# A change to a kernel

A Trainium2 kernel in raw Bass. Each change is traced through the code before it is run; then its result is given, and at the end why.

## The inputs

From the reference program:

~~~python
D_MODEL = 1024
BATCH = 1
SEQ = 512
DEPTH = 2
DEC_BATCH = 8
DEC_SEQ = 1
PAST_LEN = 1024
PAGE_SIZE = 128
ROPE_THETA = 10000.0
LN_EPS = 1e-5
NEG_INF = -1e30
ALPHA = (2 * DEPTH) ** 0.25
BETA = (8 * DEPTH) ** -0.25
N_EVEN = (DEPTH + 1) // 2
N_ODD = DEPTH // 2
WINDOW = 128
SWA_HEADS = 8
SWA_KV_HEADS = 2
SWA_HEAD_DIM = 64
SWA_GROUP = SWA_HEADS // SWA_KV_HEADS
RET_HEADS = 8
RET_DK = 64
RET_DV = 64
RET_CHUNK = 128
SWA_Q_W = SWA_HEADS * SWA_HEAD_DIM
SWA_KV_W = SWA_KV_HEADS * SWA_HEAD_DIM
RET_QK_W = RET_HEADS * RET_DK
RET_V_W = RET_HEADS * RET_DV
EVEN_SPLITS = (SWA_Q_W, SWA_KV_W, SWA_KV_W, RET_QK_W, RET_QK_W, RET_V_W, RET_V_W)
EVEN_IN_W = SWA_Q_W + 2 * SWA_KV_W + 2 * RET_QK_W + 2 * RET_V_W
EVEN_OUT_W = SWA_Q_W + RET_V_W
MLA_HEADS = 8
MLA_Q_RANK = 256
MLA_KV_RANK = 128
MLA_NOPE = 64
MLA_ROPE = 32
MLA_V = 64
MLA_IN_W = MLA_Q_RANK + MLA_KV_RANK + MLA_ROPE
MLA_ROW_W = MLA_KV_RANK + MLA_ROPE
Q_BLOCK = 128
N_MEM = 256
MEM_HEADS = 4
MOE_TOP_K = 2
~~~

The reference program's inputs, by name, type and shape:

~~~text
x_prompt: float32 [1, 512, 1024]
x_sample: float32 [8, 1, 1024]
mem_prompt: float32 [1, 256, 1024]
cache_swa_k: float32 [1, 8, 128, 2, 64]
cache_swa_v: float32 [1, 8, 128, 2, 64]
state_ret: float32 [1, 8, 8, 64, 64]
cache_mla: float32 [1, 80, 128, 160]
page_table: int32 [8, 8]
cache_mem_k: float32 [2, 8, 256, 4, 64]
cache_mem_v: float32 [2, 8, 256, 4, 64]
w_in_even: float32 [1, 1024, 2816]
swa_sink: float32 [1, 8]
ret_gn_g: float32 [1, 512]
ret_gn_b: float32 [1, 512]
w_out_even: float32 [1, 1024, 1024]
w_in_odd: float32 [1, 1024, 416]
mla_q_norm: float32 [1, 256]
mla_kv_norm: float32 [1, 128]
w_uq: float32 [1, 256, 768]
w_uk: float32 [1, 128, 8, 64]
w_uv: float32 [1, 128, 8, 64]
w_out_odd: float32 [1, 512, 1024]
w_mem_q: float32 [2, 1024, 256]
w_mem_k: float32 [2, 1024, 256]
w_mem_v: float32 [2, 1024, 256]
w_mem_o: float32 [2, 256, 1024]
moe_w_group: float32 [2, 1024, 4]
moe_b_group: float32 [2, 4]
moe_w_router: float32 [2, 1024, 16]
moe_b_router: float32 [2, 16]
moe_w_in: float32 [2, 16, 1024, 512]
moe_w_out: float32 [2, 16, 256, 1024]
ln_g: float32 [2, 3, 1024]
ln_b: float32 [2, 3, 1024]
~~~

## The kernel

This version passes the check below. Parts that the changes do not touch are left out, as marked.

~~~python
from contextlib import ExitStack
import numpy as np
import concourse.bass as bass
from concourse import mybir
F32 = mybir.dt.float32
I32 = mybir.dt.int32
U32 = mybir.dt.uint32
ALU = mybir.AluOpType
ACT = mybir.ActivationFunctionType
AX = mybir.AxisListType
P = 128
D = 1024
# ... lines 13 to 17 left out
NT = 5
# ... lines 19 to 108 left out
    before = np.arange(NE)[None, :] < np.arange(NE)[:, None]
# ... lines 110 to 116 left out
        "c_route": route, "c_zeros": np.zeros((P, D), f),
    }
SWA_BLOCKS = [(n, 4 * kv, 4, 128 if n == 0 else 256) for n in range(4) for kv in range(2)]
MEM_BLOCKS = [(n, 0, 4, 256) for n in range(4)]
MLA_BLOCKS = [(n, h, 2, 128 * (n + 1)) for n in range(4) for h in range(0, 8, 2)]
def sliding_steps(n):
    out = [("S", 0), ("S", 1), ("W", 0)]
    for i in range(n):
        out += [("T", i)] + ([("S", i + 2)] if i + 2 < n else []) + [("W", i + 1), ("O", i)]
    return out
def latent_steps(n):
    out = [("S", 0), ("S", 1), ("samples", 0)]
    for i in range(n):
        out += ([("S", i + 2)] if i + 2 < n else []) + [("T", i)] + ([("O", i - 1)] if i else [])
    return out + [("O", n - 1)]
SWA_WEAVE = [[("qr", 1)], [("qr", 2)], [("qr", 3)], [("kr", 0)], [("kr", 1)], [("kr", 2)], [("kr", 3)],
             [("vr", 0)], []]
SWA_SAMPLE = [("kwT",), ("vr", 1), ("swS",), ("g", 0), ("swT",), ("g", 1), ("vgs",), ("swO",)]
SWA_SAMPLE_ACT = [("kwT",), ("vr", 1), ("swS",), ("g", 0), ("swT",), ("g", 1), ("vgs",), ("raw",), ("swO",)]
RET_WEAVE = {("K", 0): [("memF", 0, 0), ("memF", 0, 1)], ("K", 1): [("mkv", 0, 0)], ("K", 2): [("mkv", 0, 1)], ("K", 3): [("mkT", 0)]}
def alone(i, t):
    return t == 2 and i % 3 == 1
def shared_before(i, t):
    return sum(not alone(n, t) for n in range(i))
def keys(text):
    return [tuple(int(w) if w.isdigit() else w for w in word.split(".")) for word in text.split()]
MEM_PE = [keys("""y.0 skT y.1 sU.0 sU.1 y.2 sU.2 sU.3 retG.3 x.0 x.1 sO x.2 sOt y.3 retG.4 mq.0 mq.1 S.0 x.3 mq.2 S.1 T.0 S.2
                  mq.3 O.0 T.1 S.3 T.2 y.4 kc.0 O.1 T.3 kc.1 O.2 x.4 mo.0 mq.4 mo.1 mqs mo.2 kc.2 ms kc.3 O.3 ms2 mo.3 mT xm.0 mO
                  xm.1 mOs xm.2 mo.4 lg.0 xm.3 lg.1 lg.2 xm.4 rt.0 rt.1 rt.2 lg.3 rt.4 rt.3"""),
          keys("""y.1 x.0 y.2 x.1 y.3 x.2 y.4 mq.0 mq.1 x.3 S.0 S.1 mq.2 mq.3 T.0 S.2 O.0 T.1 mo.0 T.2 x.4 O.1 O.2 mq.4 S.3
                  mo.1 mqs mo.2 kc.0 kc.1 T.3 kc.2 ms kc.3 O.3 ms2 mo.3 mT xm.0 mO xm.1 mOs xm.2 mo.4 lg.0 xm.3 lg.1 lg.2 xm.4 rt.0 rt.1
                  rt.2 lg.3 rt.4 rt.3""")]
MEM_DVE = [keys("""st.0 n.0 st.1 su.0 su.1 n.1 su.2 st.2 su.3 xa.0 n.2 xa.1 so ga.1 xa.2 qz g.4 ga.2 ga.0 st.3 n.3 mx.0 ga.3 sc.0
                   xa.3 mx.1 mx.2 sc.1 sc.2 mx.3 sc.3 st.4 n.4 xa.4 sm.0 sm.1 ga.4 sm.2 nm.0 nm.2 rm nm.1 rsc sm.3 xm.0 nm.3 xm.1
                   sm.4 hb nm.4 xm.3 xm.4"""),
           keys("""qz st.0 n.0 st.1 xa.0 n.1 ga.0 st.2 xa.1 n.2 ga.1 st.3 st.4 n.3 xa.2 n.4 ga.2 xa.3 mx.0 mx.1 ga.3 sc.0 sc.1
                   mx.2 sc.2 sm.0 xa.4 ga.4 nm.0 mx.3 sm.1 sc.3 sm.2 nm.1 nm.2 rm rsc sm.3 xm.0 nm.3 xm.1 sm.4 hb nm.4 xm.3 xm.4""")]
MEM_ACT = [keys("""kst qs tg.3 xa.0 xa.1 xa.2 tg.4 qm.0 qm.1 ex.0 qm.2 xa.3 tc.0 ex.1 ex.2 qm.3 oc.0 tc.1 ex.3 tc.2 kc.0 oc.1 tc.3
                   kc.1 oc.2 xa.4 qr qm.4 qw kc.2 kc.3 oc.3 rex mT mO xm.0 mOs xm.1 xm.2 lc.0 lc.1 lc.2 xm.3 xm.4 lc.3"""),
           keys("""xa.0 xa.1 qm.0 xa.2 qm.1 xa.3 ex.0 ex.1 qm.2 qm.3 tc.0 oc.0 ex.2 tc.1 tc.2 xa.4 oc.1 oc.2 qr ex.3 qm.4 qw kc.0
                   kc.1 tc.3 kc.2 kc.3 oc.3 rex mT mO xm.0 mOs xm.1 xm.2 lc.0 lc.1 lc.2 xm.3 xm.4 lc.3""")]
MEM_POOL = keys("""vm.0 vm.1 vm.2 vm.3 st.0 st.1 st.2 g.4 st.3 st.4 sm.0 sm.1 sm.2 sm.3 sm.4""")
def memory_job(l, name, *rest):
    norm_of = {"y": ("y", 3 * l), "x": ("xT", 3 * l), "mo": ("y", 3 * l + 1), "xm": ("xT", 3 * l + 1), "kc": ("kcT", l), "ms": ("msS", l),
               "S": ("memS", l), "T": ("memT", l), "O": ("memO", l), "mT": ("msT", l), "mO": ("msO", l)}
    if name in ("skT", "retG", "sU", "sO", "sOt"):
        return (name, *rest)
    if name == "rt":
        return (name, l)
    return (*norm_of.get(name, (name, l)), *rest)
PAGE_PE = keys("""pcT.0 pcT.1 pcT.2 pcT.3 pcT.4 pS.0 pcT.5 row.0 pcT.6 pcT.7 pS.1 row.1 pT.0 pTn.0 y.0 pT.1 pTn.1 pO.0 pO.1 pOt""")
PAGE_ACT = keys("""pcT.1 pcT.3 pcT.5 pcT.6 exp.0 exp.1 pT.0 pTn.0 pT.1 pTn.1 pO.0 pO.1""")
# ... lines 169 to 174 stand in the diff
def first_block(e):
    return CAP * e // P
def last_block(e):
    return (CAP * e + CAP - 1) // P
def block_order():
    out = [("X", 0), ("H", 0), ("X", 1)]
    for b in range(BLOCKS_M):
        out += [("H", b + 1)] if b + 1 < BLOCKS_M else []
        out += [("T", b)]
        out += [("X", b + 2)] if b + 2 < BLOCKS_M else []
        out += [("Y", b)]
    return out
LATENT_ACT = keys("""xT.0 sq.1 sq.2 mkV xT.1 sq.3 oin.0 xT.2 oin.1 xT.3 sq.4 oinT.0 oin.2 xT.4 oinT.1 oin.3 oinT.2 oin.4 ukT oinT.3 oinT.4
                       qn.1 qn.3 kn.1 qrT.0 vt.0 qrT.1 vt.1 qrT.2 qrT.3""")
LATENT_PE = [("xT", 2, 0), ("oin", 0), ("xT", 2, 1), ("oi2", 0), ("xT", 2, 2), ("oin", 1), ("xT", 2, 3), ("oinT", 0), ("oin", 2), ("xT", 2, 4), ("oinT", 1),
             ("oin", 3), ("oinT", 2), ("oin", 4), ("ukT",), ("qn", 0), ("oinT", 3), ("kn", 0), ("oinT", 4), ("qn", 1)]
LATENT_JOBS = [key for key in LATENT_PE if key[0] != "oi2" and key not in (("qn", 0), ("oinT", 3), ("kn", 0), ("oinT", 4), ("qn", 1))]
LATENT_JOBS += [("oinT", 3), ("qn", 0), ("oinT", 4), ("kn", 0), ("qn", 1)]
LATENT_QUERIES = keys("""qn.2 qn.3 qrope.0 kn.1 qrope.1 qrT.0 vt.0 qrope.2 qrT.1 vt.1 qrope.3 qrT.2 qrope.4 qrT.3""")
LATENT_GROUPS = [slice(0, P), slice(P, 2 * P), slice(2 * P, 3 * P), slice(3 * P, 416)]
LATENT_ROWS = {2: [0], 3: [1], 4: [2, 3, 4]}
LAST_TILES = [4, 0, 1, 2, 3]
LAST_ADDS = [(4, 0), (0, 0), (1, 0), (4, 1), (0, 1), (2, 0), (1, 1), (3, 0), (2, 1), (3, 1)]
LAST_DVE = [tuple(int(w) if w.isdigit() else w for w in word.split(".")) for word in
            "s.0 u.0 s.1 f.0 u.1 s.2 f.1 u.2 s.3 f.2 u.3 s.4 f.3 u.4 f.4".split()]
COMBINE_DVE = keys("""a.0 b.0 a.1 n.0 b.1 x.0 a.2 b.2 n.1 a.3 n.2 x.1 b.3 x.2 n.3 r.2 a.4 b.4 x.3 n.4 r.3 x.4 r.4""")
def psum_jobs():
    jobs = []
    jobs += [("xT", -1, t) for t in range(NT)]
    jobs += [("qa", j) for j in range(4)] + [("ka",), ("va",)]
    jobs += [("kaTok",), ("qr", 0)]
    for step, i in sliding_steps(len(SWA_BLOCKS)):
        jobs += SWA_WEAVE[i] if step == "W" else [("swa" + step, i)]
    jobs += SWA_SAMPLE
    for n in range(4):
        jobs += [("retS", n), ("retK", n)] + RET_WEAVE.get(("K", n), [])
        jobs += [("retO", n), ("retU", n)] + RET_WEAVE.get(("U", n), [])
        if n:
            jobs += [("retG", n - 1)]
    for l in range(DEPTH):
        if l == 1:
            jobs += [("mkv", 1, 0), ("mkv", 1, 1)] + LATENT_JOBS + LATENT_QUERIES
            for s, i in latent_steps(len(MLA_BLOCKS)):
                jobs += [("ql",), ("qrT", 4)] if s == "samples" else [("mla" + s, i)]
            jobs += [("pkT", 0), ("pkT", 1), ("pN",)] + [("y", 3, *key[1:]) if key[0] == "y" else key for key in PAGE_PE if key[0] != "row"]
            jobs += [("uv",)]
        jobs += [memory_job(l, *key) for key in MEM_PE[l] if key[0] not in ("ms2", "mqs", "mOs") and (key[0] != "rt" or key == ("rt", 0))]
        if l == 0:
            jobs += [("rank", 0), ("table", 0)]
        else:
            jobs += [("rank", 1), ("table", 1)]
        for s, b in block_order():
# ... lines 227 to 229 left out
def decoder_step(nc, io, outs):
# ... lines 231 to 292 left out
        before = held.setdefault(slot, [])
# ... lines 294 to 297 left out
    with ExitStack() as ctx:
# ... lines 299 to 302 left out
        PS = ctx.enter_context(nc.psum_tensor("PS", [P, 4, 1024], F32))
# ... lines 304 to 368 left out
        S = part(4, 64)
# ... lines 370 to 498 left out
        def pair(key):
            return PS[:, J[key] % 4, :]
# ... lines 501 to 548 left out
        ATT = [("swa", i, b) for i, b in enumerate(SWA_BLOCKS)]
# ... lines 550 to 555 left out
        BLOCKS = {"swa": SWA_BLOCKS, "mem0": MEM_BLOCKS, "mem1": MEM_BLOCKS, "mla": MLA_BLOCKS}
        def att_key(kind, step, i):
            return ("mem" + step, int(kind[3]), i) if kind.startswith("mem") else (kind + step, i)
        SCALE = {"swa": 0.125, "mem0": 0.125, "mem1": 0.125, "mla": 96.0 ** -0.5}
# ... lines 560 to 816 left out
                if j == 0:
                    full(pool, ("retO", 3))
                    full(pool, ("retU", 3))
                    pool.memset(q_state, 0.0).then_inc(s["q_state_zero"], 1)
                    pool.wait_ge(s["q_state_zero"], 1)
                pool.tensor_tensor(vmk[32 * j:32 * j + 8, :, :], v_tok[0:8, 4, 128 + j * P:256 + j * P].unsqueeze(1).to_broadcast([8, 8, P]),
                                   small[0:8, 24:32].unsqueeze(2).to_broadcast([8, 8, P]), ALU.mult).then_inc(s["vm_ready"], 1)
                pool.wait_ge(s["vm_ready"], j + 1)
            def tile_power(t):
                power(rstd[0:ROWS[t], t, 0:1])
            steps = {"vm": masked_values, "g": lambda n: power(st[0:8, 16:24]), "st": tile_power, "sm": tile_power}
            for key in MEM_POOL:
                steps[key[0]](*key[1:])
                if key == ("vm", 3):
                    pool.wait_ge(s["stored"], 16 * n_stored[0])
                    pool.nop().then_inc(s["stores_out"], 1)
            for l in range(DEPTH):
                if l == 1:
                    for t in range(NT):
                        pool.wait_ge(s["oin_ready"], t + 1)
                        dst = mla_p[0, 0, t * P:t * P + P] if t < 4 else mla_s[0].rearrange("b s r -> (b s) r")
                        pool.dma_start(dst, rows[0:ROWS[t], t, :]).then_inc(s["rows_out"], 16)
                    full(pool, ("oin", 4))
                    for b in range(SP_REQUESTS, DB):
                        request_pages(pool, b, "late_pages_in")
                    pool.wait_ge(s["x_ready"], NT * 2)
                    load_ln(3)
                    for key in MEM_DVE[1]:
                        if key[0] in ("st", "sm"):
                            steps[key[0]](*key[1:])
                dispatch(l)
                if l == 0:
                    for t in range(NT):
                        power(rms[0:ROWS[t], t % 2, 2:4])
                        if t == 0:
                            memory_out(1)
                    pool.wait_ge(s["stored"], 16 * n_stored[0])
                    pool.nop().then_inc(s["moe_done"], 1)
            pool.wait_ge(s["stored"], 16 * n_stored[0])
        @block.tensor
        def _(pe):
            def open_(key):
                n = J[key]
                if n >= 4:
                    pe.wait_ge(pair_free[n % 4], n // 4)
                return PS[:, n % 4, :]
            def close(mm, key):
                mm.then_inc(pair_full[J[key] % 4], 1)
            def unread_products(o, n, right=ident):
                for _ in range(n):
                    pe.matmul(o, ident[:, :], right[:, 0:o.shape[1]], start=True, stop=True)
            def transpose_x(i, t):
# ... lines 869 to 876 stand in the diff
                    mm = pe.transpose(o[:, chunk_cols(k, r)], by_k[:, k, :], ident[0:r, 0:r])
                close(mm, key)
            def group(q):
                return slice(GROUP * q, GROUP * q + GROUP)
            def quarter(q):
                return {"tile_position": (0, 96)} if q == 3 else {}
            def by_feature(key, lhs, rhs, nk, out_rows=slice(0, P), start=True, last=True):
                o = pair(key)
                for k in range(nk):
                    for h in range(2):
                        mm = pe.matmul(o[out_rows, 512 * h:512 * h + HALF], lhs(k), rhs(k)[:, HALF * h:HALF * h + HALF],
                                       start=(k == 0), stop=(k == nk - 1))
                return mm
            def attention_steps(kind, score, apply):
                blocks = BLOCKS[kind]
                base = A0[kind]
                def step_s(i):
                    key = att_key(kind, "S", i)
                    o = open_(key)
                    close(score(i, o, blocks[i]), key)
                def step_t(i):
                    key = att_key(kind, "T", i)
                    o = open_(key)
                    g, w = blocks[i][2:]
                    if kind == "mla":
                        unread_products(o[:, 896:1024], LATENT_UNREAD[blocks[i][0]])
                    pe.wait_ge(s["probs_ready"], base + i + 1)
                    b = pbuf[:, (base + i) % 2, :].rearrange("p (g w) -> p g w", g=g)
                    for c in range(w // P):
                        for h in range(g):
                            col = (c * g + h) * P
                            mm = pe.transpose(o[:, col:col + P], b[:, h, c * P:c * P + P], ident[:, :])
                    close(mm, key)
                def step_o(i):
                    key = att_key(kind, "O", i)
                    o = open_(key)
                    taken(pe, att_key(kind, "T", i))
                    g, w = blocks[i][2:]
                    v = pT[:, (base + i) % 2, :].rearrange("p (c g q) -> p c g q", g=g, q=P)
                    close(apply(i, o, blocks[i], v), key)
                return {"S": step_s, "T": step_t, "O": step_o}
            def attention(kind, score, apply, order, between=None):
                steps = {**attention_steps(kind, score, apply), "W": between, "samples": between}
                for st_, i in order:
                    steps[st_](i)
            pe.wait_ge(s["ident_in"], 16)
            for t in range(NT):
                transpose_x(-1, t)
            def memory_features(l, m):
                key = ("memF", l, m)
                o = open_(key)
                pe.wait_ge(s["mem_loaded"], 16 * (l + 1))
# ... lines 929 to 968 left out
                landed(pe, name)
                w = wview(name)
                width = cols.stop - cols.start
                for n, t in enumerate(tiles):
                    for k in range(KD):
                        mm = pe.matmul(o[0:ROWS[t], n * width:n * width + width], xT[:, k, tile_cols(t)], w[:, k, cols],
                                       start=(k == 0), stop=(k == KD - 1))
                close(mm, key)
            def chunks(what, i, j):
                name = ("ein", i + j // 2)
                chunk((what, j), name, plain(name, j % 2))
            for j in range(4):
                chunks("qa", 0, j)
            chunk(("ka",), ("ein", 2), plain(("ein", 2), 0))
            tokens(("va",), ("ein", 2), range(NT), slice(P, 2 * P))
            def project(key):
                if key[0] in ("qr", "kr"):
                    chunks(key[0], 3 if key[0] == "qr" else 5, key[1])
                elif key[0] == "vgs":
                    o = open_(key)
                    for k in range(KD):
                        for q in range(4):
                            mm = pe.matmul(o[32 * q:32 * q + 8, 0:256], xT[:, k, tile_cols(4)], wview(("ein", 7 + q))[:, k, :],
                                           start=(k == 0), stop=(k == KD - 1), **quarter(q))
                    close(mm, key)
                else:
                    name = ("ein", 7 + 2 * ("vr", "g").index(key[0]) + key[1])
                    tokens(key, name, range(4), slice(0, 256))
            key = ("kaTok",)
            o = open_(key)
            pe.wait_ge(s["rope_done"], 5)
            pe.wait_ge(s["keys_copied"], 1)
            for kv in range(2):
                pe.transpose(o[:, 64 * kv:64 * kv + 64], kaD[0:64, kv, 384:512], ident[0:64, 0:64])
                mm = pe.transpose(o[0:8, 128 + 64 * kv:192 + 64 * kv], kaD[0:64, kv, 512:520], ident[0:64, 0:64])
            close(mm, key)
            taken(pe, ("va",))
            def swa_score(i, o, blk):
                n, h0, g, w = blk
                k0 = max(n - 1, 0) * P
                o = o.rearrange("p (g w) -> p g w", g=g)
                for h in (0, 2, 1, 3):
                    b, c = 64 * (h % 2), (h0 + h) // 2
                    mm = pe.matmul(o[:, bank_pos(h), 0:w], qaT[b:b + 64, c, n * P:n * P + P],
                                   kaD[b:b + 64, h0 // 4, k0:k0 + w], start=True, stop=True)
                return mm
            def swa_apply(i, o, blk, v):
                n, h0, g, w = blk
                t0 = max(n - 1, 0)
                for b in range(2):
                    for c in range(w // P):
                        mm = pe.matmul(o[64 * b:64 * b + 64, 0:256], v_tok[:, t0 + c, 16 * h0:16 * h0 + 64],
# ... lines 1021 to 1026 stand in the diff
            attention("swa", swa_score, swa_apply, sliding_steps(len(SWA_BLOCKS)), between)
            pe.wait_ge(s["cache_in"], 16 * 2 * DB)
            pe.wait_ge(s["newk_in"], 16 * 16)
            def window_keys():
                key = ("kwT",)
                o = open_(key)
                for b in range(DB):
                    mm = pe.transpose(o[:, b * P:b * P + P], Kw[:, b, :], ident[:, :])
                close(mm, key)
            def window_scores():
                key = ("swS",)
                o = open_(key)
                taken(pe, ("kwT",))
                for b in range(DB):
                    q, i = b % 4, b // 4
                    mm = pe.matmul(o[32 * q:32 * q + 32, i * P:i * P + P], qw[:, b, :], pbuf[:, 0, b * P:b * P + P], start=True, stop=True,
                                   **quarter(q))
                close(mm, key)
            n_rows = [0]
            def window_probs_back():
                key = ("swT",)
                o = open_(key)
                n_rows[0] += 1
                pe.wait_ge(s["row_probs"], n_rows[0])
                for i in range(2):
                    mm = pe.transpose(o[:, i * P:i * P + P], sRw[:, i, :], ident[:, :])
                close(mm, key)
            def window_outputs():
                key = ("swO",)
                o = open_(key)
                taken(pe, ("swT",))
                for kv in range(2):
                    for b in range(DB):
                        for h in range(2):
                            c0 = 32 * (b % 4) + 4 * kv + h
                            mm = pe.matmul(o[64 * h:64 * h + 64, 16 * kv + b:16 * kv + b + 9:8],
                                           Vw[:, b, 64 * kv:64 * kv + 64], pTw[:, b // 4, c0:c0 + 3:2], start=True, stop=True)
                close(mm, key)
            steps = {"kwT": window_keys, "swS": window_scores, "swT": window_probs_back, "swO": window_outputs}
            for key in SWA_SAMPLE:
                if key[0] in steps:
                    steps[key[0]]()
                else:
                    project(key)
            pe.wait_ge(s["rope_done"], 13)
            taken(pe, ("vr", 1))
            def ret_gated(n):
                key = ("retG", n)
                o = open_(key)
                r = ROWS[n]
                if n == 2:
                    unread_products(o[:, 896:1024], 8)
                pe.wait_ge(s["gated_ready"], n + 1)
                for j in range(4):
                    mm = pe.transpose(o[:, j * r:j * r + r], o_t[0:r, n % 2, j * P:j * P + P], ident[0:r, 0:r])
                close(mm, key)
                if n == 3:
                    unread_products(o[:, 896:1024], 8)
            for n in range(4):
                cols = tile_cols(n)
                key = ("retS", n)
                o = open_(key)
                for h in (0, 2, 4, 6, 1, 3, 5, 7):
                    b, c = 64 * (h % 2), h // 2
                    k = 512 * (h % 2) + c * P
                    mm = pe.matmul(o[:, k:k + P], krT[b:b + 64, c, cols], qrT[b:b + 64, c, cols], start=True, stop=True)
                close(mm, key)
                key = ("retK", n)
                o = open_(key)
                for c in range(4):
                    mm = pe.transpose(o[:, c * P:c * P + P], krT[:, c, cols], ident[:, :])
                close(mm, key)
                for step in RET_WEAVE.get(("K", n), []):
# ... lines 1100 to 1105 stand in the diff
                    mm = pe.matmul(o[:, k:k + 64], retP[:, 4 * (h % 2) + h // 2, :], v_tok[:, n, 128 + 64 * h:192 + 64 * h],
                                   start=(h < 2), stop=(n == 0 and h > 5), skip_group_check=True)
                if n:
                    taken(pe, ("retU", n - 1))
                    pe.wait_ge(s["qd_ready"], n)
                    for h in range(8):
                        b, c = 64 * (h % 2), h // 2
                        k = 512 * (h % 2) + 64 * c
                        mm = pe.matmul(o[:, k:k + 64], qd[b:b + 64, c, :], S[b:b + 64, c, :],
                                       start=False, stop=(h > 5), skip_group_check=True)
                close(mm, key)
                key = ("retU", n)
                o = open_(key)
                taken(pe, ("retK", n))
                for c in range(4):
                    mm = pe.matmul(o[:, c * P:c * P + P], kd[:, c * P:c * P + P], v_tok[:, n, 128 + c * P:256 + c * P],
                                   start=True, stop=True)
                close(mm, key)
                for step in RET_WEAVE.get(("U", n), []):
                    memory_steps[step[0]](*step[1:])
                if n:
                    ret_gated(n - 1)
            def sample_keys():
                key = ("skT",)
                o = open_(key)
                for c in range(4):
                    mm = pe.matmul(o[32 * c:32 * c + 8, 0:P], krT[:, c, 512:520], ident[:, :], start=True, stop=True, **quarter(c))
                close(mm, key)
            def state_updates(j):
                if j % 2 == 0:
                    return
                pairs = [(i, open_(("sU", i))) for i in (j - 1, j)]
                taken(pe, ("skT",))
                pe.wait_ge(s["vm_ready"], j + 1)
                for h in range(2):
                    last = []
                    for i, o in pairs:
                        rows_ = slice(32 * i, 32 * i + 8)
                        last.append(pe.matmul(o[:, 512 * h:512 * h + 512], ks_tok[rows_, 0:P], vmk[rows_, 4 * h:4 * h + 4, :], start=True, stop=True,
                                              **({"tile_position": (96, 0)} if i == 3 else {})))
                for (i, o), mm in zip(pairs, last):
                    close(mm, ("sU", i))
# ... lines 1148 to 1153 stand in the diff
                    for q in range(4):
                        mm = pe.matmul(o[32 * q:32 * q + 32, 512 * i:512 * i + 256], q_state[:, 4 * i + q, :], Ss[:, 4 * i + q, :, :],
                                       start=True, stop=True, **quarter(q))
                close(mm, key)
# ... lines 1158 to 1163 stand in the diff
                        at_ = SAMPLE_OF + 8 * (2 * i + par)
                        mm = pe.matmul(o[0:8, 256 * par:256 * par + 256], small[:, at_:at_ + 8], o_state[:, i, :, :], start=(i == 0), stop=(i == 1))
                close(mm, key)
            def out_part(i, k, t):
                if i % 3 == 1:
                    return qmT[:, k, tile_cols(t)]
                if i or k >= 4:
                    return oT[:, k, tile_cols(t)]
                return o_swa[k // 2][:, k % 2, tile_cols(t)] if t < 4 else o_swa_s[:, k, :]
            def out_proj(i, t, pieces, last):
                taken(pe, last)
                key = ("y", i, t)
                o = open_(key)
                if t == NT - 1:
                    for n, name in enumerate(pieces):
                        landed(pe, name)
                        w = wview(name)
                        for k in range(2):
                            for q in range(4):
                                mm = pe.matmul(o[32 * q:32 * q + 8, 0:256], out_part(i, 2 * n + k, t), w[:, k, 256 * q:256 * q + 256],
                                               start=(n == 0 and k == 0), stop=(n == len(pieces) - 1 and k == 1), **quarter(q))
                    close(mm, key)
                    return
                for h in range(2):
                    for n, name in enumerate(pieces):
                        landed(pe, name)
                        w = wview(name)
                        for k in range(2):
                            mm = pe.matmul(o[0:ROWS[t], 512 * h:512 * h + 512], out_part(i, 2 * n + k, t),
                                           w[:, k, 512 * h:512 * h + 512], start=(n == 0 and k == 0),
                                           stop=(n == len(pieces) - 1 and k == 1))
                close(mm, key)
            retention_tail = {"skT": sample_keys, "retG": ret_gated, "sU": state_updates, "sO": state_output, "sOt": state_output_back}
            def memory_stage(l):
                pieces = [("out", l, i) for i in range(2 if l else 4)]
                def project(t):
                    out_proj(3 * l, t, pieces, (("uv",) if t == NT - 1 else ("mlaO", 4 * t + 3)) if l else ("retG", t))
                def queries(t):
                    key = ("mq", l, t)
                    o = open_(key)
                    taken(pe, ("xT", 3 * l, t))
                    landed(pe, ("mq", l))
                    w = wview(("mq", l))
                    if t == NT - 1:
                        for k in range(KD):
                            q, n = k % 4, GROUP if k < KD - 1 else 2 * DB
                            mm = pe.matmul(o[32 * q:32 * q + n, 0:256], x_flat[:, k * T + 504:k * T + 504 + n], w[:, k, :],
                                           start=(k < 4), stop=(k >= 4), **quarter(q))
                        mm.then_inc(s["queries_full"], 1)
                        return
                    r = ROWS[t]
                    for j in range(2):
                        for k in range(KD):
# ... lines 1217 to 1249 left out
                    close(mm, key)
                def sample_scores(bank):
                    key = ("msS", l)
                    if bank == 0:
                        open_(key)
                        pe.wait_ge(s["q_wide_ready"], l + 1)
                    scores = pair(key)
                    for g in (2 * bank, 2 * bank + 1):
                        taken(pe, ("kcT", l, g))
                    for hc in range(2):
                        for b in range(4 * bank, 4 * bank + 4):
                            r0 = 32 * (b % 4)
                            mm = pe.matmul(scores[r0:r0 + 32, 512 * bank:512 * bank + 256], q_wide[:, hc, b, :],
                                           KcT[:, (b // 2) % 2, b % 2, hc, :], start=(hc == 0), stop=(hc == 1), **quarter(b % 4))
                    if bank:
                        close(mm, key)
                    else:
                        mm.then_inc(s["first_scores"], 1)
                def probs_back():
                    key = ("msT", l)
                    o = open_(key)
                    n_rows[0] += 1
                    pe.wait_ge(s["row_probs"], n_rows[0])
                    for bank in range(2):
                        for c in range(2):
                            col = (2 * bank + c) * P
                            mm = pe.transpose(o[:, col:col + P], sRm[:, bank, c * P:c * P + P], ident[:, :])
                    close(mm, key)
                def sample_outputs():
                    key = ("msO", l)
                    o = open_(key)
                    taken(pe, ("msT", l))
                    pe.wait_ge(s["vc_in"], 16 * DB * (l + 1))
                    for i in range(2):
                        for c in range(2):
                            for q in range(4):
                                mm = pe.matmul(o[32 * q:32 * q + 32, 256 * i:256 * i + 256], pTm[:, i, c, 32 * q:32 * q + 32], Vc[:, 4 * i + q, c, :],
                                               start=(c == 0), stop=(c == 1), **quarter(q))
                    mm.then_inc(s["outputs_full"], 1)
                def outputs_by_head():
                    key = ("msO", l)
                    pe.wait_ge(s["output_rows"], l + 1)
                    for i in range(2):
                        for h in range(4):
                            c0 = 512 + 8 * (h // 2) + 4 * i
                            mm = pe.matmul(pair(key)[64 * (h % 2):64 * (h % 2) + 64, c0:c0 + 4], sRm[:, i, 64 * h:64 * h + 64], ident[:, h:h + 97:32],
                                           start=True, stop=True)
                    close(mm, key)
                def memory_out(t):
                    out_proj(3 * l + 1, t, [("mo", l)], ("memO", l, t) if t < 4 else ("msO", l))
                def logits(t):
                    key = ("lg", l, t)
# ... lines 1302 to 1307 stand in the diff
                        mm = pe.matmul(o[32 * q:32 * q + 32, 0:ROWS[t]], wr[:, l, k, :], xT[:, k, tile_cols(t)],
                                       start=(k < 4), stop=(k >= 4), **quarter(q))
                    close(mm, key)
                def logits_back(t):
                    key = ("rt", l)
                    o = open_(key) if t == 0 else pair(key)
                    if t == NT - 1:
                        taken(pe, ("xT", 3 * l + 1, t))
# ... lines 1316 to 1321 stand in the diff
                        close(mm, key)
                steps = {**retention_tail, "y": project, "x": lambda t: transpose_x(3 * l, t), "mq": queries, "mqs": sample_queries,
                         **attention_steps(f"mem{l}", score, apply), "kc": cache_keys, "ms": lambda: sample_scores(0),
                         "ms2": lambda: sample_scores(1), "mT": probs_back, "mO": sample_outputs, "mOs": outputs_by_head, "mo": memory_out,
                         "xm": lambda t: transpose_x(3 * l + 1, t), "lg": logits, "rt": logits_back}
                for key in MEM_PE[l]:
                    steps[key[0]](*key[1:])
            def experts(l):
                key = ("rank", l)
                o = open_(key)
                routes = route.rearrange("p a n -> p (a n)")
                pe.wait_ge(s["route_in"], 16)
                pe.matmul(o[:, 0:NT * NE], route[:, 1, :], small[:, FIRST_SLOT:FIRST_SLOT + NT * NE], start=True, stop=False)
                unread_products(o[:, 768:1024], 2, routes)
                pe.wait_ge(s["picks_ready"], l + 1)
                new = picked[:, 4:, :].rearrange("p t e -> p (t e)")
                pe.matmul(o[:, 0:NT * NE], route[:, 0, :], new, start=False, stop=False)
                pe.wait_ge(s["so_far_ready"], l + 1)
                pe.matmul(o[:, 0:NT * NE], route[:, 1, :], so_far.rearrange("p t e -> p (t e)"), start=False, stop=True).then_inc(s["rank_ready"], 1)
# ... lines 1341 to 1347 stand in the diff
                        if v == 0 and n % NT == 0:
                            pe.wait_ge(s["places_ready"], 2 * l + n // NT + 1)
                        mm = pe.matmul(o[32 * q:32 * q + 32, 512 * v:512 * v + P], hot_block[:, v, n, :], hot_place[:, n, :],
                                       start=(n < 4), stop=(n >= 2 * NT - 4), **quarter(q))
                    mm.then_inc(s[signal], 1)
                def block_table(v):
# ... lines 1354 to 1361 stand in the diff
                close(block_table(1), key)
                def rows_to_features(o, src, halfway=None):
                    by_k = src.rearrange("p (f k) -> p k f", k=KD)
                    for k in range(KD):
                        mm = pe.transpose(o[:, k * P:k * P + P], by_k[:, k, :], ident[:, :])
                        if halfway and k == KD // 2 - 1:
                            mm.then_inc(halfway, 1)
                    return mm
                def hidden(o, w, xT_, halfway=None, second_half=None):
                    for k in range(KD):
                        if second_half and k == KD // 2:
                            step_x(1)
                            taken(pe, second_half)
                        for q in range(4):
                            mm = pe.matmul(o[group(q), 0:512], xT_[:, k, group(q)], w(q, k), start=(k == 0), stop=(k == KD - 1),
                                           **quarter(q))
                        if halfway and k == KD // 2 - 1:
                            mm.then_inc(halfway, 1)
                    return mm
                def units_to_features(o, a):
                    for c in range(2):
                        mm = pe.transpose(o[:, c * P:c * P + P], a[:, c * P:c * P + P], ident[:, :])
                    return mm
                def output(o, w, a, halfway=None):
                    for h in range(2):
                        if h and halfway:
                            mm.then_inc(halfway, 1)
                        for c in range(2):
                            for q in range(4):
                                mm = pe.matmul(o[group(q), 512 * h:512 * h + 512], a[:, c, group(q)], w(q)[:, c, 512 * h:512 * h + 512],
                                               start=(c == 0), stop=(c == 1), **quarter(q))
                    return mm
                def step_x(b):
                    key = ("moeX", l, b)
                    o = open_(key)
                    if b == 0:
                        unread_products(o[:, 768:1024], 3 if l else 4, routes)
                    pe.wait_ge(xs_in[b % 3], 16 * uses(BLOCKS_M, 3, l, b))
                    close(rows_to_features(o, xs[:, b % 3, :], None if b else s["half_turned"]), key)
                def step_h(b):
                    key = ("moeH", l, b)
                    o = open_(key)
                    if b:
                        taken(pe, ("moeX", l, b))
                    else:
                        pe.wait_ge(s["half_gained"], l + 1)
                    of = block_experts(b)
                    for c in range(2):
                        for e in sorted(set(of)):
                            landed(pe, ("wi", l, e, c))
                    close(hidden(o, lambda q, k: wview(("wi", l, of[q], k // 4))[:, k % 4, :], xsT[:, b % 2, :, :], s["half_hidden"],
                                 None if b else ("moeX", l, 0)), key)
                def step_t(b):
                    key = ("moeT", l, b)
# ... lines 1416 to 1503 left out
            def latent_attention():
# ... lines 1505 to 1512 left out
                def oin(t, halves_of_it=range(2)):
                    key = ("oin", t)
                    if halves_of_it[0] == 0:
                        o = open_(key)
                        if t == 0:
                            unread_products(o[:, 896:1024], 6)
# ... lines 1519 to 1582 left out
                def q_rope_back(t):
                    key = ("qrT", t)
                    o = open_(key)
                    if t in (2, 3):
                        unread_products(o[:, 896:1024], 3)
# ... lines 1588 to 1619 left out
                                       start=False, stop=True, **({"tile_position": (b, 0)} if b == 96 else {}))
# ... lines 1621 to 1638 left out
                wide = lambda r0: {"tile_position": (0, 96)} if r0 == 96 else {}
# ... lines 1640 to 1724 left out
        def score_view(kind, i):
            g, w = BLOCKS[kind][i][2:]
            return pair(att_key(kind, "S", i)).rearrange("p (g w) -> p g w", g=g)[:, :, 0:w]
# ... lines 1728 to 1741 left out
        def _(act):
# ... lines 1743 to 1836 left out
            def attention_steps(kind):
                base = A0[kind]
                blocks = BLOCKS[kind]
                def exps(i):
# ... lines 1841 to 1843 left out
                    if kind == "swa":
# ... lines 1845 to 1849 left out
                    free(ins, att_key(kind, "S", i))
                def probs_turned(i):
                    cols = blocks[i][2] * blocks[i][3]
                    take(att_key(kind, "T", i), pT[:, (base + i) % 2, 0:cols], lambda o: o[:, 0:cols])
                def outputs(i):
                    n, h0, g, w = blocks[i]
                    if kind == "mla":
                        take(att_key(kind, "O", i), oT[:, h0 // 2, tile_cols(n)], lambda o: o[:, 0:P])
                    elif kind == "swa":
                        take(att_key(kind, "O", i), o_swa[h0 // 4][:, :, tile_cols(n)],
                             lambda o: o[:, 0:256].rearrange("p (c q) -> p c q", c=2))
                    else:
                        take(att_key(kind, "O", i), qmT[:, :, tile_cols(n)],
                             lambda o: o[:, 0:256].rearrange("p (c q) -> p c q", c=2))
                return exps, probs_turned, outputs
            def sliding_attention(between):
                exps, probs_turned, outputs = attention_steps("swa")
# ... lines 1867 to 1923 left out
            for n in range(4):
                for at_ in ("K", "U"):
                    for key in RET_WEAVE.get((at_, n), []):
# ... lines 1927 to 2143 left out
        def _(dve):
# ... lines 2145 to 2187 left out
            def attention_steps(kind):
                base = A0[kind]
                blocks = BLOCKS[kind]
                def maxima(i):
# ... lines 2192 to 2194 left out
                    full(dve, att_key(kind, "S", i))
                    v = score_view(kind, i)
                    if kind == "swa":
# ... lines 2198 to 2202 left out
                    if kind == "swa":
# ... lines 2204 to 2210 left out
                def scale(i):
                    m = (base + i) % 2
                    g = blocks[i][2]
                    taken(dve, att_key(kind, "S", i))
                    rsum = rowsum[:, m, 0:g]
                    if kind == "swa":
# ... lines 2217 to 2223 left out
            def sliding_attention(between):
                maxima, scale = attention_steps("swa")
# ... lines 2226 to 2256 left out
            def window_rows_softmax():
# ... lines 2258 to 2261 left out
                link(dve.scalar_tensor_tensor(st[:, 0:2], st[:, 24:26], SCALE["swa"], sink, ALU.mult, ALU.max))
# ... lines 2263 to 2791 left out
            def project_latents(t):
                if t == 2:
                    dve.wait_ge(s["odd_in"], 32)
                for n in LATENT_ROWS.get(t, []):
# ... lines 2796 to 2841 left out
~~~

## The check

Each version is built for the chip and then run in the instruction-level simulator with its race detector on. The run must end, and the outputs must be finite and agree with the reference within bounds. A version can fail by a data race, a semaphore race, a deadlock, NaN or inf, wrong values, a read of memory that it has not written, or a refusal by the build. The simulator fills memory that was never written with NaN and refuses most reads of bytes that still belong to an earlier tile.

## Change 1, to the kernel above

~~~diff
--- before.py
+++ after.py
@@ -169,6 +169,7 @@
 PAGE_DVE = keys("""pcT.0 pcT.2 pcT.4 max.0 pcT.7 scale.0 ga.2.0 ga.2.1 max.1 ga.3.0 scale.1 ga.3.1 ga.4.0 ga.4.1""")
 LATENT_GAINS = {12: (0, 0), 13: (0, 1), 14: (1, 0), 15: (1, 1)}
 LATENT_UNREAD = [4, 3, 1, 0]
+TURN_UNREAD = {(0, 1): 2, (0, 2): 3, (1, NT - 1): 4, (4, NT - 1): 4, (2, 0): 5}
 SP_REQUESTS = 5
 def block_experts(b):
     return [(4 * b + q) // 3 for q in range(4)]
@@ -869,8 +870,7 @@
                 key = ("xT", i, t)
                 o = open_(key)
                 r = ROWS[t]
-                if i % 3 == 1 and t == NT - 1:
-                    unread_products(o[:, 896:1024], 4)
+                unread_products(o[:, 896:1024], TURN_UNREAD.get((i, t), 0))
                 pe.wait_ge(x_in[t], 16) if i < 0 else wait_normed(pe, i, t)
                 by_k = x[0:r, t, :].rearrange("p (f k) -> p k f", k=KD)
                 for k in range(KD):
@@ -1021,6 +1021,8 @@
                                        v[:, c, 2 * b:2 * b + 2, :], start=(c == 0), stop=(c == w // P - 1))
                 return mm
             def between(n):
+                if n == 2:
+                    unread_products(pair(att_key("swa", "O", 0))[:, 896:1024], 4)
                 for key in SWA_WEAVE[n]:
                     project(key)
             project(("qr", 0))
@@ -1100,6 +1102,8 @@
                     memory_steps[step[0]](*step[1:])
                 key = ("retO", n)
                 o = open_(key)
+                if n == 0:
+                    unread_products(o[:, 896:1024], 5)
                 taken(pe, ("retS", n))
                 for h in range(8):
                     k = 512 * (h % 2) + 64 * (h // 2)
@@ -1148,6 +1152,7 @@
             def state_output():
                 key = ("sO",)
                 o = open_(key)
+                unread_products(o[:, 896:1024], 3)
                 taken(pe, ("sU", 3))
                 pe.wait_ge(s["q_state_ready"], 1)
                 for i in range(2):
@@ -1158,6 +1163,7 @@
             def state_output_back():
                 key = ("sOt",)
                 o = open_(key)
+                unread_products(o[:, 896:1024], 2)
                 taken(pe, ("sO",))
                 for par in range(2):
                     for i in range(2):
@@ -1302,6 +1308,8 @@
                     o = open_(key)
                     pe.wait_ge(s["router_in"], 16 * 8)
                     pe.wait_ge(s["wr_zero"], 1)
+                    if t == 1:
+                        unread_products(o[:, 896:1024], 4)
                     taken(pe, ("xT", 3 * l + 1, t))
                     for k in range(KD):
                         q = k % 4
@@ -1316,6 +1324,8 @@
                         for k in range(KD):
                             pe.matmul(o[0:DB, t * 32:t * 32 + 20], xT[:, k, tile_cols(t)], wr[:, l, k, 0:20], start=(k == 0), stop=(k == KD - 1))
                         return
+                    if t == 0:
+                        unread_products(o[:, 896:1024], 2)
                     taken(pe, ("lg", l, t))
                     mm = pe.matmul(o[:, t * 32:t * 32 + 20], logitT[:, tile_cols(t)], small[:, SELECT:SELECT + 20], start=True, stop=True)
                     if t == NT - 2:
@@ -1341,7 +1351,7 @@
                 close(pe.matmul(o[:, 512:512 + NT * NE], route[:, 1, :], new, start=True, stop=True), key)
                 key = ("table", l)
                 o = open_(key)
-                unread_products(o[:, 768:1024], 3, routes)
+                unread_products(o[:, 768:1024], 5, routes)
                 def block_sums(v, signal):
                     for n in range(2 * NT):
                         q = n % 4
@@ -1354,8 +1364,10 @@
                     n = (2 - v) * BLOCKS_M
                     return pe.matmul(o[:, 512 * v + 256:512 * v + 256 + n], table_rows[:, v, :], small[:, SELECT:SELECT + n], start=True, stop=True)
                 block_sums(0, "dest_sums")
+                unread_products(o[:, 768:1024], 1, routes)
                 pe.wait_ge(s["dest_rows"], l + 1)
                 block_table(0).then_inc(s["dest_table"], 1)
+                unread_products(o[:, 768:1024], 1, routes)
                 pe.wait_ge(s["gates_ready"], l + 1)
                 block_sums(1, "gate_sums")
                 pe.wait_ge(s["gate_rows"], l + 1)
~~~

### Trace

1. The diff, hunk by hunk. Every added instruction is a PE matmul from `unread_products`, with `start=True, stop=True` and no semaphore increment.
- `TURN_UNREAD`: a new table of counts keyed by (i, t).
- `transpose_x`: products into `o[:, 896:1024]` for (0,1), (0,2) and (2,0); (1,4) and (4,4) keep their 4.
- `between`: at n == 2, four products into `pair(att_key("swa", "O", 0))[:, 896:1024]`, with no `open_`.
- `retO`, n == 0: five products after `open_`.
- `sO`: three after `open_`. `sOt`: two after `open_`.
- `logits`, t == 1: four after `open_`.
- `logits_back`, t == 0: two after `open_`.
- `table`: 3 becomes 5 at `o[:, 768:1024]`, plus one after `block_sums(0, "dest_sums")` and one after `block_table(0)`.

2. Geometry. `PS` is [128, 4, 1024] fp32, so pair slot s holds two 2 KiB banks: columns 0 to 511 and 512 to 1023. Columns 768 to 1023 are in the upper bank. The operands are `ident[:, :]` and `right[:, 0:128]` or `routes[:, 0:256]` in SBUF, and the output lies inside one bank, so each is legal. `ident` is waited for by `pe.wait_ge(s["ident_in"], 16)` and `route` by `route_in` at the top of `experts`. The Trainium skill, PSUM — Partial Sum Buffer, states that two engines on one bank and quadrant at once collide even at disjoint columns, and that a first matmul clears the written-bits of the whole bank on the quadrants it writes. Each product writes all four quadrants. Two questions follow per hunk: is another engine in the upper bank, and is an accumulation open there?

3. `transpose_x`. The products follow `open_(key)`, which waits `pair_free[n % 4] >= n // 4`, so the earlier user has released the pair. For t = 0, 1, 2 the eight transposes of 128 columns follow and overwrite columns 896 to 1023. The same page states that matmuls start and complete in program order, so the transposed data lands last. `close` rides on the last transpose, and readers start after it. This hunk closes on `open_`.

4. `between(2)`: job numbers. From `psum_jobs`: xT takes 0 to 4, qa 5 to 8, ka 9, va 10, kaTok 11, qr0 12. `sliding_steps(8)` then gives S0 = 13, S1 = 14, W0: qr1 = 15; T0 = 16, S2 = 17, W1: qr2 = 18, O0 = 19; T1 = 20, S3 = 21, W2: qr3 = 22, O1 = 23. So `pair(("swaO", 0))` is slot 19 % 4 = 3, and the products go to its upper bank.

5. Who holds slot 3 at that point? PE order is O0, T1, S3, the products, qr3, O1. O0 was opened with `pair_free[3] >= 4`, so qr1 (job 15), which used both banks, was released. The next opening of slot 3 is O1, job 23, later in PE order. O0 itself writes `o[64 * b:64 * b + 64, 0:256]`, and ScalarE reads it with `lambda o: o[:, 0:256].rearrange(...)`. That read may overlap the products in time, since nothing orders them. It is in columns 0 to 255, the lower bank, while the products are in columns 896 to 1023 of the upper bank. Different bytes and a different bank: no conflict. O1 writes only the lower bank again. The next user of slot 3, job 27, opens on `pair_free[3] >= 6`, which follows the read of O1, and O1 completes after the products.

6. `retO`, n = 0. The products precede the eight matmuls with `start=(h < 2)`. h = 0 writes column 0 with start, h = 1 writes column 512 with start and clears the bits of the upper bank, including those the products set. h = 3, 5, 7 write 576, 640, 704 to 767 without start, find clear bits and overwrite. No output reaches 896, so the sums are untouched.

7. `sO` and `sOt`. `sO` writes `512 * i:512 * i + 256`, that is 0 to 255 and 512 to 767, each with start and stop, after the products. `sOt` writes `256 * par`, lower bank only. Both sets of products come after `open_` and before the closing matmul, so no reader of the pair is released early.

8. `logits(1)` and `logits_back(0)`. `lg` accumulates in columns 0 to 127, lower bank, after the products. For `rt`, the order is rt.0, rt.1, rt.2, lg.3, rt.4, rt.3; only t = 0 opens the pair and the products stand right after that `open_`. Outputs are `t * 32:t * 32 + 20`, at most column 147. The upper bank holds nothing that is used.

9. `table`, first products: after `open_`, only the count changes, and they precede all sums.

10. The product after `block_sums(0, "dest_sums")`. For v = 0 the sums go to `512 * v:512 * v + P`, columns 0 to 127, ten matmuls with `start=(n < 4)`, finished when `dest_sums` increments. Is the reader released by `dest_sums` in the upper bank? Its lines are left out. The printed lines put the sums in the lower bank, and nothing of this job other than products has been written above column 511 yet. The product clears bits of the upper bank only, where no group is open.

11. The product after `block_table(0)`. The table output starts at `512 * 0 + 256 = 256` with width `2 * BLOCKS_M`; a single matmul stays in one bank, so it ends by column 512. The reader released by `dest_table` takes lower-bank data while the product writes 768 to 1023. Next, `block_sums(1, ...)` writes 512 to 639 with start on n = 0 to 3, one per quadrant, then accumulates. `block_table(1)` writes from column 768, on top of the products' bytes, with `start=True`, so it overwrites, and it completes after them. The reader released by `gate_sums` is in the upper bank, but that increment is on a matmul later than both products.

12. Semaphores and progress. No wait or increment is added or removed; the removed condition in `transpose_x` guarded only products. Counts are unchanged, and the products wait on nothing, so no cycle arises. `n = 0` gives an empty loop. The reads of `ident` and `routes` are reads of loaded constants.

13. Weighing. No step reached a fault. The riskiest new access is the write in `between(2)` into the pair of `swaO` 0 without `open_`, unordered with the ScalarE read of that pair. It is closed by `lambda o: o[:, 0:256]` in `outputs`, which keeps the read in the lower bank, together with the job count of step 4. Next come the two table products, whose concurrent readers are left out but whose data lies in the lower bank. The version is expected to pass; a bank conflict is the residual risk.

Verdict before the run: it passes the check (chance of passing: 85 in 100).

### Result

The version passed the check. It also gave the right result on a Trainium2 chip.

## Why change 1 passed

A near version failed with a data race:

~~~text
PsumBankConflict: PSUM bank conflict (core 0): Activation READ(PS) and the earlier PE WRITE(PS) both use PSUM bank 1, partitions 0-31, and nothing orders them: the earlier instruction is PE instruction #1388 and engine Activation is only synchronized with PE instructions through #1387.
Prior Instruction I-4651 :  PE Matmult out=[dt.float32@PS_set+768:[[4096, 128], [1, 256]]] in=[dt.float32@qdec_set:[[512, 128], [1, 256]], dt.float32@ident_set:[[128, 128], [1, 128]]] start_tensor_calc=True stop_tensor_calc=True tile_size=(128, 128) tile_position=(0, 0) 
[cut]
~~~

From that version to this one:

~~~diff
--- before.py
+++ after.py
@@ -1371,5 +1371,4 @@
                 pe.wait_ge(s["gates_ready"], l + 1)
                 block_sums(1, "gate_sums")
-                unread_products(o[:, 768:1024], 1, routes)
                 pe.wait_ge(s["gate_rows"], l + 1)
                 close(block_table(1), key)
~~~

The products are harmless only while no other engine is in their bank. The Trainium skill, PSUM — Partial Sum Buffer, states that two engines on one bank and quadrant collide even at disjoint columns, and the message applies that rule.

The tightest place is `table`. Both single products write `o[:, 768:1024]`, the upper bank, after signals whose data lies in the lower bank: `dest_sums` covers columns 0 to 127, and `dest_table` starts at column 256. Both products stand before `block_sums(1, "gate_sums")`, so they complete before the increment that releases a reader of columns 512 to 639.

The near version had one more product, directly after `block_sums(1, "gate_sums")`. The message's prior instruction, I-4651, writes 256 columns at `PS_set+768`, which is bank 1. It is PE instruction #1388, and Activation is synchronized only through #1387, likely the matmul carrying `gate_sums`. The Activation read is likely that of the gate sums, in the same bank at other columns.

In the passing version the next upper-bank write is `block_table(1)`, behind `pe.wait_ge(s["gate_rows"], l + 1)`. That wait likely follows the read; its incrementer is not printed. The near version on a chip: not run.

The trace in hindsight. Step 11 decided it: the `gate_sums` reader is in the upper bank, and "that increment is on a matmul later than both products". The near version broke exactly that order. Step 13 ranked `between(2)` as riskiest and the table second; the only failure shown is in the table. The job numbers of steps 4 and 5 recount correctly (O0 = 19, slot 3; O1 = 23; O2 = 27).

Several steps rested on left-out lines: 3 on `ROWS` and `chunk_cols`, 4 and 5 on `J`, `take` and `chunk`, and 8, 10 and 11 on unprinted readers. The race detector found no reader unordered in a product's bank, and the chip run gave the right result.

To carry over. When a filler matmul is added into a PSUM pair, find every semaphore increment issued before it that releases a ScalarE or VectorE reader, and compare banks, not columns. It avoids the bank conflict if the reader is in the other bank, if the filler precedes the matmul that carries the increment, or if PE first waits for the read.
